# A change to a kernel

A Trainium2 kernel in Tile for eight cores. Each change is traced through the code before it is run; then its result is given, and at the end why.

## The inputs

From the reference program:

~~~python
D_MODEL = 1024
BATCH = 1
SEQ = 2048
DEPTH = 1
D_MIX = 2 * D_MODEL
M_WIDTH = D_MIX // 2
M_HEADS = 4
M_HD = M_WIDTH // M_HEADS
M_CHUNK = 64
CONV_K = 4
A_WIDTH = D_MIX - M_WIDTH
A_HEADS = 8
A_VHD = A_WIDTH // A_HEADS
A_QKD = A_VHD // 2
Q_BLOCK = 128
N_BUCKETS = 32
MAX_DIST = 128
EPS = 1e-6
SPLIT_SIZES = (M_WIDTH, M_WIDTH, M_WIDTH, M_WIDTH, M_WIDTH, M_HEADS, M_HEADS,
               A_WIDTH, A_WIDTH, A_WIDTH, A_WIDTH)
D_IN = 5 * M_WIDTH + 2 * M_HEADS + 4 * A_WIDTH
kernel_name = "hymba_mlstm_diffattn_hybrid"
_drawn_inputs = setup_float32
def setup_float32(seed: int = 0) -> dict:
    key = jax.random.key(0)
    ks = jax.random.split(key, 20)
    f32 = jnp.float32
    nrm = lambda k, s: jax.random.normal(k, s, f32)
    return {
        "x": nrm(ks[0], (BATCH, SEQ, D_MODEL)),
        "c": nrm(ks[1], (BATCH, D_MODEL)),
        "norm_w": 1.0 + 0.02 * nrm(ks[2], (DEPTH, D_MODEL)),
        "w_ada": 0.3 * D_MODEL ** -0.5 * nrm(ks[3], (DEPTH, D_MODEL, 3 * D_MODEL)),
        "b_ada": 0.01 * nrm(ks[4], (DEPTH, 3 * D_MODEL)),
        "w_in": D_MODEL ** -0.5 * nrm(ks[5], (DEPTH, D_MODEL, D_IN)),
        "b_i": 0.1 * nrm(ks[6], (DEPTH, M_HEADS)),
        "b_f": jnp.linspace(3.0, 6.0, M_HEADS, dtype=f32)[None, :] + 0.1 * nrm(ks[7], (DEPTH, M_HEADS)),
        "conv_q_w": CONV_K ** -0.5 * nrm(ks[8], (DEPTH, CONV_K, M_WIDTH)),
        "conv_k_w": CONV_K ** -0.5 * nrm(ks[9], (DEPTH, CONV_K, M_WIDTH)),
        "m_norm_w": 1.0 + 0.02 * nrm(ks[10], (DEPTH, M_WIDTH)),
        "lambda_q1": 0.1 * nrm(ks[11], (DEPTH, A_QKD)),
        "lambda_k1": 0.1 * nrm(ks[12], (DEPTH, A_QKD)),
        "lambda_q2": 0.1 * nrm(ks[13], (DEPTH, A_QKD)),
        "lambda_k2": 0.1 * nrm(ks[14], (DEPTH, A_QKD)),
        "a_norm_w": 1.0 + 0.02 * nrm(ks[15], (DEPTH, A_VHD)),
        "rel_bias": 0.5 * nrm(ks[16], (N_BUCKETS, A_HEADS)),
        "w_out": D_MIX ** -0.5 * nrm(ks[17], (DEPTH, D_MIX, D_MODEL)),
        "final_norm_w": 1.0 + 0.02 * nrm(ks[18], (D_MODEL,)),
    }
def setup_float32(seed=0):
    import zlib
    import numpy as np
    out = dict(_drawn_inputs(seed))
    spreads = {}
    factors = {'norm_w': 8.0,
     'b_ada': 8.0,
     'b_i': 200.0,
     'b_f': 2.739,
     'conv_q_w': 4.28,
     'conv_k_w': 4.174,
     'm_norm_w': 150.683,
     'lambda_q1': 6.966,
     'lambda_k1': 8.0,
     'lambda_q2': 8.0,
     'lambda_k2': 8.0,
     'a_norm_w': 120.134,
     'rel_bias': 5.043,
     'final_norm_w': 25.344}
    for name, (base, spread) in spreads.items():
        noise = np.random.default_rng([zlib.crc32(name.encode()), seed]).standard_normal(out[name].shape)
        drawn = base * np.exp(spread * noise) if base else spread * noise
        out[name] = __import__('jax').numpy.asarray(drawn.astype(out[name].dtype))
    for name, factor in factors.items():
        out[name] = (out[name] * factor).astype(out[name].dtype)
    return out
def setup_inputs():
    return {k: jnp.asarray(v).astype(jnp.bfloat16) for k, v in setup_float32(0).items()}
~~~

## The kernel

This version passes the check below. Parts that the changes do not touch are left out, as marked.

~~~python
import numpy as np
import ml_dtypes
import concourse.bass as bass
from concourse import mybir
from concourse.kernels.custom_comms.mesh import tile_mesh_allgather_device, tile_mesh_alltoall_device
F32 = mybir.dt.float32
BF = mybir.dt.bfloat16
FH = mybir.dt.float16
AF = mybir.ActivationFunctionType
ALU = mybir.AluOpType
AX = mybir.AxisListType
G8 = [list(range(8))]
LN64 = float(np.log(64.0))
def input_shard_spec():
    c8 = ("core_a", "core_b", "hbm")
    h4 = ("core_a", "core_b")
    return {
        "w_ada": (None, None, c8),
        "b_ada": (None, c8),
        "b_i": (None, h4),
        "b_f": (None, h4),
        "conv_q_w": (None, None, c8),
        "conv_k_w": (None, None, c8),
        "rel_bias": (None, c8),
    }
def _consts():
# ... lines 27 to 34 left out
    oh = np.zeros((33, 383), np.float32)
# ... lines 36 to 41 left out
    pair = np.tile(np.eye(64, dtype=np.float32), (2, 2))
    return ident, tri, anti, mask, np.ascontiguousarray(oh[:, ::-1]), pair
def kernel(tc, ins, outs):
# ... lines 45 to 51 left out
    val_d = nc.dram_tensor("val_d", [383], FH, kind="Internal")
# ... lines 53 to 57 left out
    with ExitStack() as es:
        OV = es.enter_context(tc.tile_pool(name="over", bufs=1))
        P = es.enter_context(tc.tile_pool(name="keep", bufs=1))
        R = es.enter_context(tc.tile_pool(name="rot", bufs=2))
        PS = es.enter_context(tc.tile_pool(name="ps", bufs=2, space=bass.MemoryType.PSUM))
        K = 1024
        RB = 56 * K
        RC = 88 * K
        def ov(shape, dt, name, off):
            return OV.tile(shape, dt, name=name, offset=off)
        def sbk():
            return PS.tile([128, 512], F32, name="sbk", tag="sbk", bufs=4)
        def mid():
            return PS.tile([128, 512], F32, name="mid", tag="mid")
        def sm():
            return PS.tile([128, 512], F32, name="sm", tag="sm")
        rows = P.tile([16, 128], BF, name="rows")
# ... lines 75 to 78 left out
        cf = P.tile([128, 384], F32, name="cf")
        nc.scalar.dma_start(out=cf[:], in_=c_f32[:, :])
        identf, tri, pairm = cf[:, 0:128], cf[:, 128:256], cf[:, 256:384]
        bada = P.tile([3, 128], BF, name="bada")
        nc.scalar.dma_start(out=bada[:], in_=ins["b_ada"][0].rearrange("(j p) -> j p", p=128))
        ch = P.tile([128, 256], FH, name="ch")
# ... lines 85 to 87 left out
        def xload(q):
            nc.sync.dma_start(out=xt[q][:], in_=x[512 * q : 512 * q + 512, :].rearrange("(a p) d -> p a d", p=128))
        xload(0)
        neghalf = P.tile([128, 16], F32, name="neghalf")
        nc.gpsimd.memset(neghalf[:], -0.5)
        onesr = P.tile([1, 128], F32, name="onesr")
        nc.gpsimd.memset(onesr[:], 1.0)
        ones2 = P.tile([128, 128], F32, name="ones2")
        nc.gpsimd.memset(ones2[:], 1.0)
        thc = P.tile([8, 128], F32, name="thc")
        nc.scalar.activation(out=thc[:], in_=rows[0:8, :], func=AF.Tanh, scale=0.5)
        sc8 = P.tile([16, 128], F32, name="sc8")
# ... lines 100 to 103 left out
        cT = P.tile([128, 8], FH, name="cT")
        nc.vector.tensor_scalar(out=cT[:], in0=pt[:, 0:8], scalar1=0.5, scalar2=None, op0=ALU.mult)
        nwT = P.tile([128, 8], F32, name="nwT")
        nc.vector.tensor_copy(out=nwT[:], in_=pt[:, 8:16])
        badf = P.tile([3, 128], F32, name="badf")
# ... lines 109 to 111 left out
        bcol = P.tile([128, 3], F32, name="bcol")
# ... lines 113 to 117 left out
        own = P.tile([128, 3], F32, name="own")
# ... lines 119 to 121 left out
        agin = P.tile([3, 128], F32, name="agin")
# ... lines 123 to 128 left out
        md = P.tile([128, 24], F32, name="md")
        nc.vector.tensor_copy(out=md[:], in_=pg[:, 0:24])
        shiftT = md[:, 0:8]
        gT = P.tile([128, 8], F32, name="gT")
# ... lines 133 to 136 left out
        def wload(dst, src, n):
            nc.sync.dma_start(out=w[:, :, dst : dst + n], in_=w_in[:, :, bass.ds(src, n)])
        wload(0, pid * 128, 128)
        wload(128, pid * 128 + 1024, 128)
        cb = P.tile([128, 256], BF, name="cb")
        nc.sync.dma_start(out=cb[:], in_=c_bf[:, :])
        identb, maskb = cb[:, 0:128], cb[:, 128:256]
        cw = P.tile([4, 256], BF, name="cw")
# ... lines 145 to 153 left out
        lamr = P.tile([1, 4, 64], BF, name="lamr")
        for i, k in enumerate(("lambda_q1", "lambda_q2", "lambda_k1", "lambda_k2")):
            nc.sync.dma_start(out=lamr[:, i, :], in_=ins[k][:, :])
        oh = ov([33, 383], F32, "oh", 54 * K + 256)
        nc.sync.dma_start(out=oh[:], in_=c_oh[:, :])
        rbb = P.tile([32, 1], BF, name="rbb")
        nc.sync.dma_start(out=rbb[:], in_=ins["rel_bias"][:, :])
        nwr = P.tile([9, 128], BF, name="nwr")
        nc.sync.dma_start(out=nwr[0:8, :], in_=ins["m_norm_w"][0].rearrange("(k p) -> k p", p=128))
        nc.sync.dma_start(out=nwr[8:9, :], in_=ins["a_norm_w"][:, :])
        gbr = P.tile([1, 2], BF, name="gbr")
# ... lines 165 to 175 left out
        def rstat(q):
            ss = R.tile([128, 4], F32, name="ss")
# ... lines 178 to 184 left out
            rs = R.tile([128, 4], F32, name="rs")
            nc.gpsimd.tensor_scalar(out=ss[:], in0=ss[:], scalar1=1.0 / 1024, scalar2=1e-6, op0=ALU.mult, op1=ALU.add)
            nc.gpsimd.tensor_tensor(out=rs[:], in0=ss[:], in1=neghalf[:, 0:4], op=ALU.pow)
            dg = R.tile([128, 4, 128], FH, name="dgx", bufs=4)
# ... lines 189 to 191 left out
        def hgen(a, b):
            for cch in range(a, b):
                dg = dgs[cch] if cch in dgs else rstat(cch)
                for k in range(8):
                    ph = mid()
                    for t in range(4):
                        nc.tensor.matmul(ph[:, t * 128 : t * 128 + 128], xt[cch][:, t, k * 128 : k * 128 + 128], dg[:, t, :], start=True, stop=True)
                    dst = hT[:, k, cch * 512 : cch * 512 + 512]
                    if k % 2:
                        nc.vector.tensor_scalar(out=dst, in0=ph[:], scalar1=gT[:, k : k + 1], scalar2=shiftT[:, k : k + 1], op0=ALU.mult, op1=ALU.add)
                    else:
                        nc.scalar.activation(out=dst, in_=ph[:], func=AF.Identity, scale=gT[:, k : k + 1], bias=shiftT[:, k : k + 1])
                    yield 512
        qks, vms = {}, {}
        halo = P.tile([128, 2, 4], BF, name="halo")
        nc.gpsimd.memset(halo[:], 0.0)
        aq = P.tile([128, 2048], FH, name="aq")
        kz = [P.tile([128, 2048], FH, name=f"kz{m}") for m in range(2)]
        nc.gpsimd.memset(kz[0][64:128, :], 0.0)
        nc.gpsimd.memset(kz[1][0:64, :], 0.0)
        va = P.tile([128, 16, 128], FH, name="va")
        ga = P.tile([128, 16, 128], BF, name="ga")
        gat = P.tile([128, 16, 2], F32, name="gat")
        stA = P.tile([128, 8, 388], BF, name="stA", tag="stA")
        stB = P.tile([64, 8, 388], BF, name="stB")
        stD = P.tile([64, 8, 388], BF, name="stD")
        stages = {0: stA, 1: stB, 2: stD}
        for t_ in (stA, stB, stD):
            nc.gpsimd.memset(t_[:, :, 257:258], 0.0)
            nc.gpsimd.memset(t_[:, :, 387:388], 0.0)
        ALL = slice(0, 128)
        def dests(c):
            if c < 8:
                return [(ALL, stA, c)]
            st = stB if c < 12 else stD
            return [(slice(64 * h, 64 * h + 64), st, 2 * (c % 4) + h) for h in range(2)]
        dgc = P.tile([128, 8, 128], BF, name="dgc")
        def pgates(a, b):
            for tp in range(a, b):
                yield from pgate(tp)
        def pg_late():
            yield from pgates(4, 8)
            yield from gates()
        def pgate(tp):
# ... lines 236 to 244 left out
            ta = R.tile([128, 2, 128], BF, name="ta")
# ... lines 246 to 249 left out
        def proj(cch):
            tk = slice(cch * 512, cch * 512 + 512)
            qk = OV.tile([128, 4, 512], BF, name="qk", offset=RC, bufs=3)
            own = R.tile([128, 2, 512], BF, name="qko")
            vm = R.tile([128, 4, 129], BF, name="vm", bufs=3)
# ... lines 255 to 257 left out
            def conv(j):
                y = mid()
                for tp in range(4):
                    nc.tensor.matmul(y[:], dgc[:, 4 * j + tp, :], raws[j][:, 1 + tp : 513 + tp], start=(tp == 0), stop=(tp == 3))
                th = R.tile([128, 512], BF, name="cth", bufs=2)
                nc.scalar.activation(out=th[:], in_=y[:], func=AF.Tanh, scale=0.5)
                nc.vector.scalar_tensor_tensor(out=own[:, j, :], in0=th[:], scalar=1.0, in1=y[:], op0=ALU.add, op1=ALU.mult)
            def group(col):
                ph = mid()
                for k in range(8):
                    nc.tensor.matmul(ph[:], w[:, k, col : col + 128], hT[:, k, tk], start=(k == 0), stop=(k == 7))
                    if k % 2 and k < 7:
                        yield 1024
                return ph
            for j in range(2):
                ph = yield from group(j * 128)
                raw = R.tile([128, 516], BF, name="raw", bufs=2)
# ... lines 275 to 291 left out
            def exchange():
                evq = ov([128, 8, 1024], BF, f"evq{cch}", RB)
                tile_mesh_allgather_device(tc, evq[:], own[:].rearrange("p a b -> p (a b)"), "R p f -> S p R f", replica_groups=G8)
                nc.sync.dma_start(out=qk[:].rearrange("p a b -> p (a b)"), in_=evq[:, bass.ds(hid * 2, 2), :].rearrange("p a b -> p (a b)"))
# ... lines 296 to 300 left out
            for t in range(4):
# ... lines 302 to 309 left out
                tz = R.tile([128, 256], BF, name="tz")
                nc.scalar.activation(out=tz[:], in_=pb[:, 128:384], func=AF.Tanh, scale=0.5)
                u = R.tile([128, 128], BF, name="u")
                nc.vector.scalar_tensor_tensor(out=u[:], in0=tz[:, 128:256], scalar=1.0, in1=pb[:, 256:384], op0=ALU.add, op1=ALU.mult)
                for ps_, st, b in dests(tt):
                    nc.vector.scalar_tensor_tensor(out=st[:, b, 258:386], in0=tz[ps_, 0:128], scalar=1.0, in1=u[ps_, :], op0=ALU.add, op1=ALU.mult)
                yield 1024
        def segs_of(qb):
            ke = (qb + 1) * 128
            return [(s0, min(s0 + 512, ke)) for s0 in range(0, ke, 512)]
        def s_unit(qb, st, si, m):
# ... lines 321 to 332 left out
            pp = R.tile([128, 512], FH, name="pp", bufs=16)
# ... lines 334 to 336 left out
        def s_start(qb):
            return {
                "nm": R.tile([128, 2, 4], F32, name="nm", bufs=3),
                "l": R.tile([128, 2, 4], F32, name="l", bufs=3),
                "p": {},
            }
        def s_end(qb, st):
            ns = len(segs_of(qb))
            nm, l = st["nm"], st["l"]
            cf_ = R.tile([128, 2, 4], F32, name="cf_", bufs=3)
            if ns == 1:
                nc.vector.reciprocal(out=cf_[:, :, 0], in_=l[:, :, 0])
                nc.vector.tensor_tensor(out=cf_[:, :, 0], in0=cf_[:, :, 0], in1=lamv[:], op=ALU.mult)
            else:
                mm = R.tile([128, 2], F32, name="mm")
                nc.vector.tensor_reduce(out=mm[:], in_=nm[:, :, 0:ns], axis=AX.X, op=ALU.min)
                ee = R.tile([128, 2, 4], F32, name="ee")
                nc.vector.tensor_tensor(out=ee[:, :, 0:ns], in0=mm[:].unsqueeze(2).to_broadcast([128, 2, ns]), in1=nm[:, :, 0:ns], op=ALU.subtract)
                nc.scalar.activation(out=ee[:, :, 0:ns], in_=ee[:, :, 0:ns], func=AF.Exp)
                nc.vector.tensor_tensor(out=l[:, :, 0:ns], in0=l[:, :, 0:ns], in1=ee[:, :, 0:ns], op=ALU.mult)
                lt = R.tile([128, 2], F32, name="lt")
                nc.vector.tensor_reduce(out=lt[:], in_=l[:, :, 0:ns], axis=AX.X, op=ALU.add)
                nc.vector.reciprocal(out=lt[:], in_=lt[:])
                nc.vector.tensor_tensor(out=lt[:], in0=lt[:], in1=lamv[:], op=ALU.mult)
                nc.vector.tensor_tensor(out=cf_[:, :, 0:ns], in0=ee[:, :, 0:ns], in1=lt[:].unsqueeze(2).to_broadcast([128, 2, ns]), op=ALU.mult)
            dg = R.tile([128, 2, 4, 128], FH, name="dga")
            for m in range(2):
                for si in range(ns):
                    nc.vector.tensor_scalar(out=dg[:, m, si, :], in0=identh, scalar1=cf_[:, m, si : si + 1], scalar2=None, op0=ALU.mult)
            st["dg"] = dg
            st["po"] = None
        def w_unit(qb, st, g):
            s0, s1 = segs_of(qb)[g]
            n = s1 - s0
            pw = mid()
            for i in range(n // 128):
                for m in range(2):
                    nc.tensor.matmul(pw[:, i * 128 : i * 128 + 128], st["p"][m, g][:, i * 128 : i * 128 + 128], st["dg"][:, m, g, :], start=(m == 0), stop=(m == 1))
            wt = R.tile([128, 512], FH, name="wt", bufs=3)
            nc.scalar.copy(out=wt[:, 0:n], in_=pw[:, 0:n])
            st["wt", g] = wt
            return 2 * n
        def av_unit(qb, st, g):
# ... lines 380 to 386 left out
            if s1 == (qb + 1) * 128:
                sq = R.tile([128, 128], BF, name="sqa")
                s2 = R.tile([128, 1], F32, name="s2")
                nc.scalar.activation(out=sq[:], in_=po[:, 0:128], func=AF.Square, accum_out=s2[:])
                for ps_, stg, b in dests(qb):
                    nc.vector.tensor_tensor(out=stg[:, b, 0:128], in0=po[ps_, 0:128], in1=ga[ps_, qb, :], op=ALU.mult)
                    nc.vector.tensor_copy(out=stg[:, b, 386:387], in_=s2[ps_, :])
            return s1 - s0
        LAG = 2
        def attn_all():
            wq, avq, step = [], [], 0
            def pop_w():
                qb, st, g, ready = wq.pop(0)
                avq.append((qb, st, g))
                return w_unit(qb, st, g)
            for qb in range(16):
                st = s_start(qb)
                ns = len(segs_of(qb))
                for si in range(ns):
                    yield s_unit(qb, st, si, 0)
                    if wq and wq[0][3] <= step:
                        yield pop_w()
                    yield s_unit(qb, st, si, 1)
                    if len(avq) > 1 or (avq and not (wq and wq[0][3] <= step)):
                        yield av_unit(*avq.pop(0))
                    step += 1
                s_end(qb, st)
                wq += [(qb, st, g, step + LAG) for g in range(ns)]
                if qb in (3, 7, 11, 13):
                    yield -1
            while wq or avq:
                if wq:
                    yield pop_w()
                if len(avq) > 1 or not wq:
                    yield av_unit(*avq.pop(0))
            yield -1
        gg = {}
        def gates():
            li = P.tile([128, 16], F32, name="li")
            nc.vector.tensor_scalar(out=li[:], in0=gat[:, :, 0], scalar1=sconst[:, 26:27], scalar2=None, op0=ALU.add)
            f = P.tile([128, 16], F32, name="f")
            nc.vector.tensor_scalar(out=f[:], in0=gat[:, :, 1], scalar1=sconst[:, 27:28], scalar2=None, op0=ALU.add)
            e = P.tile([128, 16], F32, name="e")
# ... lines 430 to 432 left out
            lf = P.tile([128, 16], F32, name="lf")
# ... lines 434 to 438 left out
            tot = P.tile([128, 16], F32, name="tot")
            nc.vector.tensor_copy(out=tot[:], in_=pc[:, 16:32])
            inc = P.tile([128, 17], F32, name="inc")
            nc.vector.memset(inc[:, 0:1], 0.0)
            nc.vector.tensor_tensor_scan(out=inc[:, 1:17], data0=ones2[:, 0:16], data1=tot[:], initial=0.0, op0=ALU.mult, op1=ALU.add)
            B = P.tile([128, 16], F32, name="B")
            nc.vector.tensor_tensor(out=B[:], in0=pc[:, 0:16], in1=inc[:, 0:16], op=ALU.add)
            a = P.tile([128, 16], F32, name="a")
# ... lines 447 to 450 left out
            aT = P.tile([16, 128], F32, name="aT")
            nc.vector.tensor_copy(out=aT[:], in_=pa[0:16, 0:128])
            cm = P.tile([16, 128], F32, name="cm")
# ... lines 454 to 457 left out
            cr = P.tile([1, 16], F32, name="cr")
            nc.vector.tensor_copy(out=cr[:], in_=pb_[0:1, 0:16])
            mr = P.tile([1, 17], F32, name="mr")
# ... lines 461 to 465 left out
            mpc = P.tile([16, 1], F32, name="mpc")
            nc.vector.tensor_copy(out=mpc[:], in_=pd[0:16, 0:1])
            Mt = P.tile([128, 128], BF, name="Mt")
            nc.gpsimd.memset(Mt[:], 0.0)
            nc.vector.tensor_scalar(out=Mt[0:16, :], in0=cm[:], scalar1=mpc[:], scalar2=None, op0=ALU.max)
            Mtf = P.tile([16, 128], F32, name="Mtf")
            nc.vector.tensor_copy(out=Mtf[:], in_=Mt[0:16, :])
            mrb = P.tile([1, 17], BF, name="mrb")
            nc.vector.tensor_copy(out=mrb[:], in_=mr[:])
            mrf = P.tile([1, 17], F32, name="mrf")
# ... lines 476 to 480 left out
            Mc = P.tile([128, 33], F32, name="Mc")
            nc.vector.tensor_copy(out=Mc[:], in_=pe_[:, 0:33])
            M, Mp, Me = Mc[:, 0:16], Mc[:, 16:32], Mc[:, 17:33]
            ex = P.tile([128, 4, 16], F32, name="ex")
# ... lines 485 to 489 left out
            ab = P.tile([128, 16], F32, name="ab")
            nc.vector.tensor_scalar(out=ab[:], in0=a[:], scalar1=-LN64, scalar2=None, op0=ALU.add)
            nidb = P.tile([128, 16], BF, name="nidb")
            nc.vector.tensor_scalar(out=nidb[:], in0=identb[:, 0:16], scalar1=-1.0, scalar2=None, op0=ALU.mult)
            gg.update(wq=ex[:, 0, :], dec=ex[:, 1, :], ws=ex[:, 2, :], em=ex[:, 3, :], ab=ab, Mt=Mt, nidb=nidb)
        C = P.tile([128, 258], F32, name="C")
        nc.gpsimd.memset(C[:], 0.0)
        cbf = [None]
        def m_head(c):
# ... lines 499 to 509 left out
            D = R.tile([128, 128], BF, name="D")
            nc.scalar.activation(out=D[:], in_=pd[:, 0:128], func=AF.Exp, bias=gg["ab"][:, c : c + 1])
            W = R.tile([128, 128], BF, name="W")
            nc.vector.tensor_tensor(out=W[:], in0=pd[:, 128:256], in1=D[:], op=ALU.mult)
            kw = None
            if c < 15:
                kw = R.tile([128, 256], BF, name="kw")
                nc.scalar.activation(out=kw[:], in_=pk, func=AF.Copy, scale=gg["ws"][:, c : c + 1])
            return W, kw
        def m_body(c, W, kw):
            tk = slice(c % 4 * 128, c % 4 * 128 + 128)
            qk = [qks[c // 4][:, j, :] for j in range(4)]
            vm = vms[c // 4][:, c % 4, :]
            pn = sm()
            if c:
                for d in range(2):
                    nc.tensor.matmul(pn[:, 129:258], qk[2 * d][:, tk], cbf[0][:, d * 129 : d * 129 + 129], start=(d == 0), stop=(d == 1))
            nc.tensor.matmul(pn[:, 0:129], W[:], vm, start=True, stop=True)
            if c:
                tmp = R.tile([128, 129], F32, name="tmp")
                nc.scalar.activation(out=tmp[:], in_=pn[:, 129:258], func=AF.Copy, scale=gg["wq"][:, c : c + 1])
            for ps_, st, b in dests(c):
                if c:
                    nc.vector.tensor_tensor(out=st[:, b, 128:257], in0=pn[ps_, 0:129], in1=tmp[ps_, :], op=ALU.add)
                else:
                    nc.vector.tensor_copy(out=st[:, b, 128:257], in_=pn[ps_, 0:129])
                den = st[:, b, 256:257]
                nc.vector.scalar_tensor_tensor(out=den, in0=den, scalar=-1.0, in1=den, op0=ALU.mult, op1=ALU.max)
                nc.vector.tensor_tensor(out=den, in0=den, in1=gg["em"][ps_, c : c + 1], op=ALU.max)
        def m_state(c, kw):
            vm = vms[c // 4][:, c % 4, :]
            pC = sm()
            for d in range(2):
                nc.tensor.matmul(pC[:, d * 129 : d * 129 + 129], kw[:, d * 128 : d * 128 + 128], vm, start=True, stop=True)
            nc.vector.scalar_tensor_tensor(out=C[:], in0=C[:], scalar=gg["dec"][:, c : c + 1], in1=pC[:, 0:258], op0=ALU.mult, op1=ALU.add)
            cn = R.tile([128, 258], BF, name="cn")
            nc.scalar.copy(out=cn[:], in_=C[:])
            return cn
        def mlstm4(cch):
            heads = {}
            for c in range(4 * cch, 4 * cch + 5):
                if c < 4 * cch + 4:
                    heads[c] = m_head(c)
                    yield 768
                p = c - 1
                if p >= 4 * cch:
                    W, kw = heads.pop(p)
                    cn = m_state(p, kw) if p < 15 else None
                    yield 258
                    m_body(p, W, kw)
                    cbf[0] = cn
                    yield 387
        gbc, gbc2 = ov([128, 1024], F32, "gbc", 44 * K), ov([128, 512], F32, "gbc2", 52 * K)
        fnw, fnw2 = ov([128, 1024], BF, "fnw", 50 * K), ov([128, 512], BF, "fnw2", 54 * K)
        xrA, xrB = ov([128, 1024], BF, "xrA", 48 * K), ov([128, 512], BF, "xrB", 55 * K)
        xrD = P.tile([128, 512], BF, name="xrD")
        T0 = {0: 0, 1: 1024, 2: 1536}
        acts = {}
        def outconst():
            nc.sync.dma_start(out=fnw[:], in_=ins["final_norm_w"][:].partition_broadcast(128))
            nc.sync.dma_start(out=xrA[:], in_=x[bass.ds(pid * 128, 128), :])
            for pc, xr in ((1, xrB), (2, xrD)):
                for h in range(2):
                    nc.sync.dma_start(out=xr[64 * h : 64 * h + 64, :], in_=x[bass.ds(pid * 64 + T0[pc], 64), 512 * h : 512 * h + 512])
            gcol = md[:, 16:24]
            for hf in range(2):
                pgb = mid()
                for j in range(4):
                    nc.tensor.matmul(pgb[:, j * 128 : j * 128 + 128], gcol[:, 4 * hf + j : 4 * hf + j + 1].to_broadcast([128, 128]), identf, start=True, stop=True)
                nc.vector.tensor_copy(out=gbc[:, hf * 512 : hf * 512 + 512], in_=pgb[:])
                hs, pp_ = slice(hf * 512, hf * 512 + 512), slice(64 * hf, 64 * hf + 64)
                nc.vector.tensor_copy(out=gbc2[pp_, :], in_=gbc[pp_, hs])
                nc.vector.tensor_copy(out=fnw2[pp_, :], in_=fnw[pp_, hs])
        def a2a(pc):
            T = 64 if pc else 128
            act = ov([T, 8, 388], BF, f"act{pc}", RC + 8 * K)
            tile_mesh_alltoall_device(tc, act[:], stages[pc][:], replica_groups=G8)
            acts[pc] = act
        def outp(pc):
            T = 64 if pc else 128
            act = acts[pc]
            num, den, gmv = act[:, :, 128:256], act[:, 0:8:2, 256], act[:, :, 258:386]
            ssq = act[:, :, 386]
            v = R.tile([T, 12], F32, name=f"v{T}")
            nc.vector.tensor_scalar(out=v[:, 4:12], in0=ssq, scalar1=1.0 / 128, scalar2=1e-6, op0=ALU.mult, op1=ALU.add)
            bst = R.tile([T, 8, 6], F32, name=f"bst{T}")
            mv = R.tile([T, 4, 2], F32, name=f"mv{T}")
            for b in range(8):
                nc.vector.bn_stats(out=bst[:, b, :], in_=num[:, b, :])
            for h in range(4):
                nc.vector.bn_aggr(out=mv[:, h, :], in_=bst[:, 2 * h : 2 * h + 2, :])
            d2 = R.tile([T, 4], F32, name=f"d2{T}")
            nc.vector.tensor_tensor(out=d2[:], in0=den, in1=den, op=ALU.mult)
            nc.vector.scalar_tensor_tensor(out=v[:, 0:4], in0=d2[:], scalar=1e-6, in1=mv[:, :, 1], op0=ALU.mult, op1=ALU.add)
            rr = R.tile([T, 12], F32, name=f"rr{T}")
            nc.gpsimd.tensor_tensor(out=rr[:], in0=v[:], in1=neghalf[0:T, 0:12], op=ALU.pow)
            aT_ = ov([128, 16, T], BF, f"aT{pc}", 32 * K)
            for b in range(8):
                nc.scalar.activation(out=act[:, b, 0:128], in_=act[:, b, 0:128], func=AF.Copy, scale=rr[:, 4 + b : 5 + b])
            for h in range(4):
                nc.vector.tensor_scalar(out=num[:, 2 * h : 2 * h + 2, :], in0=num[:, 2 * h : 2 * h + 2, :], scalar1=mv[:, h, 0:1], scalar2=rr[:, h : h + 1], op0=ALU.subtract, op1=ALU.mult)
                nc.vector.tensor_tensor(out=num[:, 2 * h : 2 * h + 2, :], in0=num[:, 2 * h : 2 * h + 2, :], in1=gmv[:, 2 * h : 2 * h + 2, :], op=ALU.mult)
            yield 1
            for g in (1, 0):
                pk = PS.tile([128, 8, T], BF, name="pk2", tag="mid")
                for j in range(8):
                    nc.tensor.transpose(pk[:, j, :], act[:, j, 128 - 128 * g : 256 - 128 * g], identb[0:T, 0:T])
                    if j == 3:
                        yield 512
                if g:
                    nc.scalar.activation(out=aT_[:, 8:16, :], in_=pk[:], func=AF.Copy, scale=wsc[:, 8:9])
                else:
                    nc.vector.tensor_tensor(out=aT_[:, 0:8, :], in0=pk[:], in1=wsc[:, 0:8].unsqueeze(2).to_broadcast([128, 8, T]), op=ALU.mult)
                yield 512
            order = list(range(8, 16)) + list(range(8))
            zs = R.tile([128, 2], F32, name="zs")
            if T == 128:
                z = ov([128, 1024], F32, f"z{pc}", 36 * K)
                for hf in range(2):
                    py = mid()
                    hs = slice(hf * 512, hf * 512 + 512)
                    for i, kt in enumerate(order):
                        nc.tensor.matmul(py[:], aT_[:, kt, :], (wom if kt < 8 else woa)[:, kt % 8, hs], start=(i == 0), stop=(i == 15))
                        if i % 2:
                            yield 1024
                    nc.vector.tensor_tensor(out=z[:, hs], in0=py[:], in1=gbc[:, hs], op=ALU.mult)
                    nc.vector.tensor_tensor(out=z[:, hs], in0=z[:, hs], in1=xrA[:, hs], op=ALU.add)
                zj = ov([128, 1024], BF, f"zj{pc}", 42 * K)
                nc.scalar.activation(out=zj[:], in_=z[:], func=AF.Square, accum_out=zs[:, 0:1])
                tot = zs[:, 0:1]
            else:
                z = ov([128, 512], F32, f"z{pc}", 36 * K)
                py = mid()
                for i, kt in enumerate(order):
                    for hf in range(2):
                        nc.tensor.matmul(py[64 * hf : 64 * hf + 64, :], aT_[:, kt, :], (wom if kt < 8 else woa)[:, kt % 8, hf * 512 : hf * 512 + 512], start=(i == 0), stop=(i == 15))
                    if i % 2:
                        yield 1024
                nc.vector.tensor_tensor(out=z[:], in0=py[:], in1=gbc2[:], op=ALU.mult)
                nc.vector.tensor_tensor(out=z[:], in0=z[:], in1=(xrB if pc == 1 else xrD)[:], op=ALU.add)
                zj = ov([128, 512], BF, f"zj{pc}", 42 * K)
                nc.scalar.activation(out=zj[:], in_=z[:], func=AF.Square, accum_out=zs[:, 0:1])
                pz = sm()
                nc.tensor.matmul(pz[:, 0:1], pairm, zs[:, 0:1], start=True, stop=True)
                tot = pz[:, 0:1]
            nc.vector.tensor_scalar(out=zs[:, 1:2], in0=tot, scalar1=1.0 / 1024, scalar2=1e-6, op0=ALU.mult, op1=ALU.add)
            zr = R.tile([128, 1], F32, name="zr")
            nc.gpsimd.tensor_tensor(out=zr[:], in0=zs[:, 1:2], in1=neghalf[:, 0:1], op=ALU.pow)
            zo = ov([T, 1024], BF, f"zo{pc}", 40 * K)
            if T == 128:
                nc.vector.scalar_tensor_tensor(out=zo[:], in0=z[:], scalar=zr[:], in1=fnw[:], op0=ALU.mult, op1=ALU.mult)
            else:
                for hf in range(2):
# ... lines 663 to 666 left out
            nc.sync.dma_start(out=out[0, T0[pc] : T0[pc] + 8 * T, :].rearrange("(r p) d -> p r d", p=T), in_=ev[:])
        def run(streams):
            live = [[g, tot, 0] for g, tot in streams]
            while live:
                it = min(live, key=lambda v: v[2] / v[1])
                c = next(it[0], None)
                if c is None or c < 0:
                    live.remove(it)
                else:
                    it[2] += c
        def chain(*gs):
            for g in gs:
                yield from g
        def a2a_gen(pc):
            a2a(pc)
            yield 1
        def outconst_gen():
            outconst()
            yield 1024
        run([(hgen(0, 1), 1)])
        sconst = P.tile([128, 28], F32, name="sconst")
        def conv_consts():
            pcb = PS.tile([128, 1024], BF, name="pcb", tag="sm")
            for j in range(2):
                nc.tensor.transpose(pcb[:, 4 * j : 4 * j + 4], cw[:, 128 * j : 128 * j + 128], identb[0:4, 0:4])
            nc.vector.tensor_copy(out=sconst[:, 0:8], in_=pcb[:, 0:8])
            for i in range(8):
                nc.vector.tensor_scalar(out=dgc[:, i, :], in0=identb, scalar1=sconst[:, i : i + 1], scalar2=None, op0=ALU.mult)
# ... lines 695 to 698 left out
        nwf = P.tile([9, 128], F32, name="nwf")
        nc.vector.tensor_copy(out=nwf[:], in_=nwr[:])
        nc.tensor.transpose(pcw[:, 16:25], nwf[:], identf[0:9, 0:9])
        lp = P.tile([1, 2, 64], F32, name="lp")
        nc.vector.tensor_tensor(out=lp[:], in0=lamr[:, 0:2, :], in1=lamr[:, 2:4, :], op=ALU.mult)
        ls = P.tile([1, 8], F32, name="ls")
# ... lines 705 to 711 left out
        lamv = P.tile([128, 2], F32, name="lamv")
        nc.vector.memset(lamv[:], 1.0)
        nc.vector.tensor_copy(out=lamv[:, 1:2], in_=sconst[:, 25:26])
        rbx = P.tile([33, 1], F32, name="rbx")
# ... lines 716 to 719 left out
        vrow = P.tile([1, 383], FH, name="vrow")
        nc.vector.tensor_copy(out=vrow[:], in_=pv[0:1, 0:383])
        nc.scalar.dma_start(out=val_d[:].unsqueeze(0), in_=vrow[:])
        bt = P.tile([128, 256], FH, name="bt")
        nc.scalar.dma_start(out=bt[:], in_=bass.AP(val_d, 0, [[1, 128], [1, 256]]))
        wsc = P.tile([128, 9], F32, name="wsc")
# ... lines 726 to 731 left out
        late[0]()
        att = attn_all()
        cost = [5 * 128 * (qb + 1) + 512 for qb in range(16)]
        atot = [sum(cost[a:b]) for a, b in ((0, 4), (4, 8), (8, 12), (12, 14), (14, 16))]
        run([(att, atot[0]), (chain(hgen(2, 4), pgates(0, 8), gates()), 40000), (proj(1), 39000)])
        woa = ov([128, 8, 1024], BF, "woa", RB + 16 * K)
        w_out = ins["w_out"][0].rearrange("(k p) n -> p k n", p=128)
        nc.sync.dma_start(out=woa[:], in_=w_out[:, 8:16, :])
        run([(att, atot[1]), (chain(mlstm4(0), mlstm4(1)), 11400), (proj(2), 39000)])
        run([(att, atot[2]), (mlstm4(2), 5700), (proj(3), 39000)])
        wom = ov([128, 8, 1024], BF, "wom", RB)
        nc.sync.dma_start(out=wom[:], in_=w_out[:, 0:8, :])
        a2a(0)
        run([(att, atot[3]), (mlstm4(3), 4500), (chain(outconst_gen(), outp(0)), 20000)])
        a2a(1)
        run([(att, atot[4]), (outp(1), 9500)])
        a2a(2)
        run([(outp(2), 1)])
~~~

## The check

Each version is built for the chip and then run in the instruction-level simulator with its race detector on. The run must end, and the outputs must be finite and agree with the reference within bounds. A version can fail by a data race, a semaphore race, a deadlock, NaN or inf, wrong values, a read of memory that it has not written, or a refusal by the build. The simulator fills memory that was never written with NaN and refuses most reads of bytes that still belong to an earlier tile. Tile gives a tile its slot at its first write; tiles of one tag take their slots in the order in which the code first writes them, while other ready work may be reordered; a deadlock over slots is found when the kernel is built.

## Change 1, to the kernel above

~~~diff
--- before.py
+++ after.py
@@ -61,8 +61,8 @@
         R = es.enter_context(tc.tile_pool(name="rot", bufs=2))
         PS = es.enter_context(tc.tile_pool(name="ps", bufs=2, space=bass.MemoryType.PSUM))
         K = 1024
-        RB = 56 * K
-        RC = 88 * K
+        RB = 56 * K + 512
+        RC = 88 * K + 512
         def ov(shape, dt, name, off):
             return OV.tile(shape, dt, name=name, offset=off)
         def sbk():
@@ -154,7 +154,7 @@
         lamr = P.tile([1, 4, 64], BF, name="lamr")
         for i, k in enumerate(("lambda_q1", "lambda_q2", "lambda_k1", "lambda_k2")):
             nc.sync.dma_start(out=lamr[:, i, :], in_=ins[k][:, :])
-        oh = ov([33, 383], F32, "oh", 54 * K + 256)
+        oh = ov([33, 383], F32, "oh", 54 * K)
         nc.sync.dma_start(out=oh[:], in_=c_oh[:, :])
         rbb = P.tile([32, 1], BF, name="rbb")
         nc.sync.dma_start(out=rbb[:], in_=ins["rel_bias"][:, :])
@@ -212,19 +212,16 @@
         va = P.tile([128, 16, 128], FH, name="va")
         ga = P.tile([128, 16, 128], BF, name="ga")
         gat = P.tile([128, 16, 2], F32, name="gat")
-        stA = P.tile([128, 8, 388], BF, name="stA", tag="stA")
-        stB = P.tile([64, 8, 388], BF, name="stB")
-        stD = P.tile([64, 8, 388], BF, name="stD")
-        stages = {0: stA, 1: stB, 2: stD}
-        for t_ in (stA, stB, stD):
-            nc.gpsimd.memset(t_[:, :, 257:258], 0.0)
-            nc.gpsimd.memset(t_[:, :, 387:388], 0.0)
-        ALL = slice(0, 128)
+        TP = {0: 128, 1: 64, 2: 64}
+        stm = {pc: P.tile([TP[pc], 8, 258], BF, name=f"stm{pc}") for pc in range(3)}
+        sta = {pc: P.tile([TP[pc], 8, 130], BF, name=f"sta{pc}") for pc in range(3)}
+        for pc in range(3):
+            nc.gpsimd.memset(stm[pc][:, :, 129:130], 0.0)
+            nc.gpsimd.memset(sta[pc][:, :, 129:130], 0.0)
         def dests(c):
             if c < 8:
-                return [(ALL, stA, c)]
-            st = stB if c < 12 else stD
-            return [(slice(64 * h, 64 * h + 64), st, 2 * (c % 4) + h) for h in range(2)]
+                return [(slice(0, 128), 0, c)]
+            return [(slice(64 * h, 64 * h + 64), 1 if c < 12 else 2, 2 * (c % 4) + h) for h in range(2)]
         dgc = P.tile([128, 8, 128], BF, name="dgc")
         def pgates(a, b):
             for tp in range(a, b):
@@ -311,8 +308,8 @@
                 nc.scalar.activation(out=tz[:], in_=pb[:, 128:384], func=AF.Tanh, scale=0.5)
                 u = R.tile([128, 128], BF, name="u")
                 nc.vector.scalar_tensor_tensor(out=u[:], in0=tz[:, 128:256], scalar=1.0, in1=pb[:, 256:384], op0=ALU.add, op1=ALU.mult)
-                for ps_, st, b in dests(tt):
-                    nc.vector.scalar_tensor_tensor(out=st[:, b, 258:386], in0=tz[ps_, 0:128], scalar=1.0, in1=u[ps_, :], op0=ALU.add, op1=ALU.mult)
+                for ps_, pc, b in dests(tt):
+                    nc.vector.scalar_tensor_tensor(out=stm[pc][:, b, 130:258], in0=tz[ps_, 0:128], scalar=1.0, in1=u[ps_, :], op0=ALU.add, op1=ALU.mult)
                 yield 1024
         def segs_of(qb):
             ke = (qb + 1) * 128
@@ -388,11 +385,12 @@
                 sq = R.tile([128, 128], BF, name="sqa")
                 s2 = R.tile([128, 1], F32, name="s2")
                 nc.scalar.activation(out=sq[:], in_=po[:, 0:128], func=AF.Square, accum_out=s2[:])
-                for ps_, stg, b in dests(qb):
-                    nc.vector.tensor_tensor(out=stg[:, b, 0:128], in0=po[ps_, 0:128], in1=ga[ps_, qb, :], op=ALU.mult)
-                    nc.vector.tensor_copy(out=stg[:, b, 386:387], in_=s2[ps_, :])
+                for ps_, pc, b in dests(qb):
+                    nc.vector.tensor_tensor(out=sta[pc][:, b, 0:128], in0=po[ps_, 0:128], in1=ga[ps_, qb, :], op=ALU.mult)
+                    nc.vector.tensor_copy(out=sta[pc][:, b, 128:129], in_=s2[ps_, :])
             return s1 - s0
         LAG = 2
+        hooks = {}
         def attn_all():
             wq, avq, step = [], [], 0
             def pop_w():
@@ -412,7 +410,9 @@
                     step += 1
                 s_end(qb, st)
                 wq += [(qb, st, g, step + LAG) for g in range(ns)]
-                if qb in (3, 7, 11, 13):
+                if qb in hooks:
+                    hooks[qb]()
+                if qb in (3, 7, 11):
                     yield -1
             while wq or avq:
                 if wq:
@@ -528,12 +528,13 @@
             if c:
                 tmp = R.tile([128, 129], F32, name="tmp")
                 nc.scalar.activation(out=tmp[:], in_=pn[:, 129:258], func=AF.Copy, scale=gg["wq"][:, c : c + 1])
-            for ps_, st, b in dests(c):
+            for ps_, pc, b in dests(c):
+                st = stm[pc]
                 if c:
-                    nc.vector.tensor_tensor(out=st[:, b, 128:257], in0=pn[ps_, 0:129], in1=tmp[ps_, :], op=ALU.add)
+                    nc.vector.tensor_tensor(out=st[:, b, 0:129], in0=pn[ps_, 0:129], in1=tmp[ps_, :], op=ALU.add)
                 else:
-                    nc.vector.tensor_copy(out=st[:, b, 128:257], in_=pn[ps_, 0:129])
-                den = st[:, b, 256:257]
+                    nc.vector.tensor_copy(out=st[:, b, 0:129], in_=pn[ps_, 0:129])
+                den = st[:, b, 128:129]
                 nc.vector.scalar_tensor_tensor(out=den, in0=den, scalar=-1.0, in1=den, op0=ALU.mult, op1=ALU.max)
                 nc.vector.tensor_tensor(out=den, in0=den, in1=gg["em"][ps_, c : c + 1], op=ALU.max)
         def m_state(c, kw):
@@ -559,11 +560,12 @@
                     m_body(p, W, kw)
                     cbf[0] = cn
                     yield 387
-        gbc, gbc2 = ov([128, 1024], F32, "gbc", 44 * K), ov([128, 512], F32, "gbc2", 52 * K)
-        fnw, fnw2 = ov([128, 1024], BF, "fnw", 50 * K), ov([128, 512], BF, "fnw2", 54 * K)
-        xrA, xrB = ov([128, 1024], BF, "xrA", 48 * K), ov([128, 512], BF, "xrB", 55 * K)
+        gbc, gbc2 = ov([128, 1024], F32, "gbc", 44 * K), ov([128, 512], F32, "gbc2", RC + 6 * K)
+        fnw, fnw2 = ov([128, 1024], BF, "fnw", RC + 4 * K), ov([128, 512], BF, "fnw2", RC + 8 * K)
+        xrA, xrB = ov([128, 1024], BF, "xrA", 48 * K), ov([128, 512], BF, "xrB", RC + 9 * K)
         xrD = P.tile([128, 512], BF, name="xrD")
         T0 = {0: 0, 1: 1024, 2: 1536}
+        AOFF = {0: 50 * K + 256, 1: RC + 10 * K, 2: 50 * K + 256}
         acts = {}
         def outconst():
             nc.sync.dma_start(out=fnw[:], in_=ins["final_norm_w"][:].partition_broadcast(128))
@@ -580,47 +582,100 @@
                 hs, pp_ = slice(hf * 512, hf * 512 + 512), slice(64 * hf, 64 * hf + 64)
                 nc.vector.tensor_copy(out=gbc2[pp_, :], in_=gbc[pp_, hs])
                 nc.vector.tensor_copy(out=fnw2[pp_, :], in_=fnw[pp_, hs])
+        def a2a_m(pc):
+            T = TP[pc]
+            actm = ov([T, 8, 258], BF, f"actm{pc}", AOFF[pc])
+            tile_mesh_alltoall_device(tc, actm[:], stm[pc][:], replica_groups=G8)
+            acts[pc, "m"] = actm
+        def a2a_a(pc):
+            T = TP[pc]
+            acta = ov([T, 8, 130], BF, f"acta{pc}", AOFF[pc] + 4128)
+            tile_mesh_alltoall_device(tc, acta[:], sta[pc][:], replica_groups=G8)
+            acts[pc, "a"] = acta
         def a2a(pc):
-            T = 64 if pc else 128
-            act = ov([T, 8, 388], BF, f"act{pc}", RC + 8 * K)
-            tile_mesh_alltoall_device(tc, act[:], stages[pc][:], replica_groups=G8)
-            acts[pc] = act
-        def outp(pc):
-            T = 64 if pc else 128
-            act = acts[pc]
-            num, den, gmv = act[:, :, 128:256], act[:, 0:8:2, 256], act[:, :, 258:386]
-            ssq = act[:, :, 386]
-            v = R.tile([T, 12], F32, name=f"v{T}")
-            nc.vector.tensor_scalar(out=v[:, 4:12], in0=ssq, scalar1=1.0 / 128, scalar2=1e-6, op0=ALU.mult, op1=ALU.add)
+            a2a_m(pc)
+            a2a_a(pc)
+        def rsqrt(out_, in_):
+            nc.scalar.activation(out=out_, in_=in_, func=AF.Ln)
+            nc.scalar.activation(out=out_, in_=out_, func=AF.Exp, scale=-0.5)
+        def out_m(pc):
+            T, act = TP[pc], acts[pc, "m"]
+            num, den, gmv = act[:, :, 0:128], act[:, 0:8:2, 128], act[:, :, 130:258]
             bst = R.tile([T, 8, 6], F32, name=f"bst{T}")
             mv = R.tile([T, 4, 2], F32, name=f"mv{T}")
             for b in range(8):
                 nc.vector.bn_stats(out=bst[:, b, :], in_=num[:, b, :])
             for h in range(4):
                 nc.vector.bn_aggr(out=mv[:, h, :], in_=bst[:, 2 * h : 2 * h + 2, :])
-            d2 = R.tile([T, 4], F32, name=f"d2{T}")
-            nc.vector.tensor_tensor(out=d2[:], in0=den, in1=den, op=ALU.mult)
-            nc.vector.scalar_tensor_tensor(out=v[:, 0:4], in0=d2[:], scalar=1e-6, in1=mv[:, :, 1], op0=ALU.mult, op1=ALU.add)
-            rr = R.tile([T, 12], F32, name=f"rr{T}")
-            nc.gpsimd.tensor_tensor(out=rr[:], in0=v[:], in1=neghalf[0:T, 0:12], op=ALU.pow)
-            aT_ = ov([128, 16, T], BF, f"aT{pc}", 32 * K)
+            v = R.tile([T, 4], F32, name=f"v{T}")
+            nc.vector.tensor_tensor(out=v[:], in0=den, in1=den, op=ALU.mult)
+            nc.vector.scalar_tensor_tensor(out=v[:], in0=v[:], scalar=1e-6, in1=mv[:, :, 1], op0=ALU.mult, op1=ALU.add)
+            rr = R.tile([T, 4], F32, name=f"rr{T}")
+            rsqrt(rr[:], v[:])
+            for h in range(4):
+                nb = num[:, 2 * h : 2 * h + 2, :]
+                nc.vector.tensor_scalar(out=nb, in0=nb, scalar1=mv[:, h, 0:1], scalar2=rr[:, h : h + 1], op0=ALU.subtract, op1=ALU.mult)
+                nc.vector.tensor_tensor(out=nb, in0=nb, in1=gmv[:, 2 * h : 2 * h + 2, :], op=ALU.mult)
+            yield 1
+            aT_ = ov([128, 8, T], BF, f"aTm{pc}", 32 * K)
+            pk = PS.tile([128, 8, T], BF, name="pk2", tag="mid")
+            for j in range(8):
+                nc.tensor.transpose(pk[:, j, :], num[:, j, :], identb[0:T, 0:T])
+                if j == 3:
+                    yield 512
+            nc.vector.tensor_tensor(out=aT_[:], in0=pk[:], in1=wsc[:, 0:8].unsqueeze(2).to_broadcast([128, 8, T]), op=ALU.mult)
+            acts[pc, "mT"] = aT_
+            yield 512
+        def out_a(pc):
+            T, act = TP[pc], acts[pc, "a"]
+            va_ = R.tile([T, 8], F32, name=f"va{T}")
+            nc.vector.tensor_scalar(out=va_[:], in0=act[:, :, 128], scalar1=1.0 / 128, scalar2=1e-6, op0=ALU.mult, op1=ALU.add)
+            rsqrt(va_[:], va_[:])
             for b in range(8):
-                nc.scalar.activation(out=act[:, b, 0:128], in_=act[:, b, 0:128], func=AF.Copy, scale=rr[:, 4 + b : 5 + b])
-            for h in range(4):
-                nc.vector.tensor_scalar(out=num[:, 2 * h : 2 * h + 2, :], in0=num[:, 2 * h : 2 * h + 2, :], scalar1=mv[:, h, 0:1], scalar2=rr[:, h : h + 1], op0=ALU.subtract, op1=ALU.mult)
-                nc.vector.tensor_tensor(out=num[:, 2 * h : 2 * h + 2, :], in0=num[:, 2 * h : 2 * h + 2, :], in1=gmv[:, 2 * h : 2 * h + 2, :], op=ALU.mult)
+                ab = act[:, b, 0:128]
+                if b % 2:
+                    nc.scalar.activation(out=ab, in_=ab, func=AF.Copy, scale=va_[:, b : b + 1])
+                else:
+                    nc.vector.tensor_scalar(out=ab, in0=ab, scalar1=va_[:, b : b + 1], scalar2=None, op0=ALU.mult)
             yield 1
-            for g in (1, 0):
-                pk = PS.tile([128, 8, T], BF, name="pk2", tag="mid")
-                for j in range(8):
-                    nc.tensor.transpose(pk[:, j, :], act[:, j, 128 - 128 * g : 256 - 128 * g], identb[0:T, 0:T])
-                    if j == 3:
-                        yield 512
-                if g:
-                    nc.scalar.activation(out=aT_[:, 8:16, :], in_=pk[:], func=AF.Copy, scale=wsc[:, 8:9])
-                else:
-                    nc.vector.tensor_tensor(out=aT_[:, 0:8, :], in0=pk[:], in1=wsc[:, 0:8].unsqueeze(2).to_broadcast([128, 8, T]), op=ALU.mult)
-                yield 512
+            aT_ = ov([128, 8, T], BF, f"aTa{pc}", 34 * K)
+            pk = PS.tile([128, 8, T], BF, name="pk2", tag="mid")
+            for j in range(8):
+                nc.tensor.transpose(pk[:, j, :], act[:, j, 0:128], identb[0:T, 0:T])
+                if j == 3:
+                    yield 512
+            nc.scalar.activation(out=aT_[:], in_=pk[:], func=AF.Copy, scale=wsc[:, 8:9])
+            acts[pc, "aT"] = aT_
+            yield 512
+        def py_mm(pc, py, part, first, last):
+            T = TP[pc]
+            aT_, wx = (acts[pc, "mT"], wom) if part == "m" else (acts[pc, "aT"], woa)
+            for kt in range(8):
+                for hf in range(2):
+                    nc.tensor.matmul(py[64 * hf : 64 * hf + 64, :], aT_[:, kt, :], wx[:, kt, hf * 512 : hf * 512 + 512], start=(first and kt == 0), stop=(last and kt == 7))
+                if kt % 2:
+                    yield 1024
+        pys = {}
+        def out_m2():
+            yield from out_m(2)
+            pys[2] = sm()
+            yield from py_mm(2, pys[2], "m", True, False)
+        def out_a2():
+            yield from out_a(2)
+            yield from py_mm(2, pys[2], "a", False, True)
+            yield from out_z(2, pys[2])
+        def outp(pc):
+            yield from out_m(pc)
+            yield from out_a(pc)
+            if pc == 0:
+                yield from out_z(0, None)
+            else:
+                py = mid()
+                yield from py_mm(pc, py, "m", True, False)
+                yield from py_mm(pc, py, "a", False, True)
+                yield from out_z(pc, py)
+        def out_z(pc, py):
+            T = TP[pc]
             order = list(range(8, 16)) + list(range(8))
             zs = R.tile([128, 2], F32, name="zs")
             if T == 128:
@@ -629,7 +684,8 @@
                     py = mid()
                     hs = slice(hf * 512, hf * 512 + 512)
                     for i, kt in enumerate(order):
-                        nc.tensor.matmul(py[:], aT_[:, kt, :], (wom if kt < 8 else woa)[:, kt % 8, hs], start=(i == 0), stop=(i == 15))
+                        aT_, wx = (acts[pc, "mT"], wom) if kt < 8 else (acts[pc, "aT"], woa)
+                        nc.tensor.matmul(py[:], aT_[:, kt % 8, :], wx[:, kt % 8, hs], start=(i == 0), stop=(i == 15))
                         if i % 2:
                             yield 1024
                     nc.vector.tensor_tensor(out=z[:, hs], in0=py[:], in1=gbc[:, hs], op=ALU.mult)
@@ -639,12 +695,6 @@
                 tot = zs[:, 0:1]
             else:
                 z = ov([128, 512], F32, f"z{pc}", 36 * K)
-                py = mid()
-                for i, kt in enumerate(order):
-                    for hf in range(2):
-                        nc.tensor.matmul(py[64 * hf : 64 * hf + 64, :], aT_[:, kt, :], (wom if kt < 8 else woa)[:, kt % 8, hf * 512 : hf * 512 + 512], start=(i == 0), stop=(i == 15))
-                    if i % 2:
-                        yield 1024
                 nc.vector.tensor_tensor(out=z[:], in0=py[:], in1=gbc2[:], op=ALU.mult)
                 nc.vector.tensor_tensor(out=z[:], in0=z[:], in1=(xrB if pc == 1 else xrD)[:], op=ALU.add)
                 zj = ov([128, 512], BF, f"zj{pc}", 42 * K)
@@ -654,7 +704,7 @@
                 tot = pz[:, 0:1]
             nc.vector.tensor_scalar(out=zs[:, 1:2], in0=tot, scalar1=1.0 / 1024, scalar2=1e-6, op0=ALU.mult, op1=ALU.add)
             zr = R.tile([128, 1], F32, name="zr")
-            nc.gpsimd.tensor_tensor(out=zr[:], in0=zs[:, 1:2], in1=neghalf[:, 0:1], op=ALU.pow)
+            rsqrt(zr[:], zs[:, 1:2])
             zo = ov([T, 1024], BF, f"zo{pc}", 40 * K)
             if T == 128:
                 nc.vector.scalar_tensor_tensor(out=zo[:], in0=z[:], scalar=zr[:], in1=fnw[:], op0=ALU.mult, op1=ALU.mult)
@@ -732,18 +782,20 @@
         late[0]()
         att = attn_all()
         cost = [5 * 128 * (qb + 1) + 512 for qb in range(16)]
-        atot = [sum(cost[a:b]) for a, b in ((0, 4), (4, 8), (8, 12), (12, 14), (14, 16))]
+        atot = [sum(cost[a:b]) for a, b in ((0, 4), (4, 8), (8, 12), (12, 16))]
         run([(att, atot[0]), (chain(hgen(2, 4), pgates(0, 8), gates()), 40000), (proj(1), 39000)])
         woa = ov([128, 8, 1024], BF, "woa", RB + 16 * K)
         w_out = ins["w_out"][0].rearrange("(k p) n -> p k n", p=128)
         nc.sync.dma_start(out=woa[:], in_=w_out[:, 8:16, :])
         run([(att, atot[1]), (chain(mlstm4(0), mlstm4(1)), 11400), (proj(2), 39000)])
+        hooks[9] = lambda: a2a(0)
+        hooks[12] = lambda: a2a(1)
         run([(att, atot[2]), (mlstm4(2), 5700), (proj(3), 39000)])
         wom = ov([128, 8, 1024], BF, "wom", RB)
         nc.sync.dma_start(out=wom[:], in_=w_out[:, 0:8, :])
-        a2a(0)
-        run([(att, atot[3]), (mlstm4(3), 4500), (chain(outconst_gen(), outp(0)), 20000)])
-        a2a(1)
-        run([(att, atot[4]), (outp(1), 9500)])
-        a2a(2)
-        run([(outp(2), 1)])
+        def a2a_m2():
+            a2a_m(2)
+            yield 1
+        run([(att, atot[3]), (chain(mlstm4(3), a2a_m2()), 10000), (chain(outconst_gen(), outp(0), outp(1), out_m2()), 36500)])
+        a2a_a(2)
+        run([(out_a2(), 1)])
~~~

### Trace

1. Hunks in the diff's order.
   - `RB`, `RC` move up 512 bytes, and `oh` drops to 54K.
   - `stA/stB/stD` (388 columns) become `stm[pc]` (258) and `sta[pc]` (130). `dests` now returns a piece index.
   - The `proj` gate write moves to `stm[pc][:, b, 130:258]`. The `av_unit` tail moves to `sta[pc][:, b, 0:129]`.
   - `attn_all` gains `hooks`, called after `s_end`, and no longer yields -1 at qb 13.
   - `m_body` writes `stm` columns 0 to 128.
   - `gbc2`, `fnw`, `fnw2`, `xrB` move to RC+4K..RC+10K; `AOFF` places the receive buffers.
   - `a2a` splits into `a2a_m` and `a2a_a`; `outp` splits into `out_m`, `out_a`, `py_mm`, `out_z`. The GpSimd `pow` in these becomes ScalarE Ln then Exp.
   - The schedule issues `a2a(0)` at hook 9 and `a2a(1)` at hook 12. `pys[2] = sm()` is held across a run boundary.

2. Overlay bytes. `actm0` takes 8*258*2 = 4128 bytes and `acta0` takes 8*130*2 = 2080. From 50K+256 = 51456 they reach 55584 and 57664. `RB` is 57856, so `evq` and `wom` are clear of them. `oh` at 54K = 55296 ends at 56828, also below `RB`; its reads precede the runs. The declaration of `w` is not printed, so its upper end cannot be confirmed here. Nine 128-column groups plus two gates would be 1154*16 = 18464 bytes, which from 32K would end at 51232, below 51456.

3. Do the moved output constants hit a live `qk`? Each `qk` buffer is 4*512*2 = 4096 bytes, giving slots RC, RC+4K, RC+8K. Chunk groups 0, 1, 2, 3 use slots 0, 1, 2, 0. `fnw` and `gbc2` sit in slot 1, last read by `mlstm4(1)` in the second run. `fnw2`, `xrB` and the start of `actm1` sit in slot 2, last read by `mlstm4(2)` in the third run. `outconst` and hook 12 both come in the fourth run, and slot 0, which `mlstm4(3)` reads, is untouched.

4. Are all bytes of `stm` written before each exchange? Columns 0:129 come from `m_body`, column 129 from the memset, 130:258 from `proj`. For piece 0, chunks 0 to 7 are complete by the end of the second run (`chain(mlstm4(0), mlstm4(1))`, with `proj(1)` earlier). For piece 1, chunks 8 to 11 finish with `mlstm4(2)` in the third run. For piece 2, `a2a_m2` is chained behind `mlstm4(3)`. All covered.

5. Are all bytes of `sta[0]` written before hook 9? The write in `av_unit` happens only under `if s1 == (qb + 1) * 128`, so the last segment of each block decides. Segments per block: 1 for qb 0-3, 2 for 4-7, 3 for 8-11, 4 for 12-15. Each step pops at most one `w_unit` and at most one `av_unit`; a block's entries become ready at `step + LAG`, using the step after its last increment.
   - Steps 0-2: nothing ready. Steps 3, 4, 5, 6 handle blocks 0, 1, 2, 3, each w and av.
   - Step 7: head is 4_0, ready 8, so no pop.
   - Step 8 pops 4_0, without an av since 4_1 is also ready. Step 9 pops 4_1, av 4_0. Step 10: 5_0, av 4_1. Step 11: 5_1, av 5_0.
   - qb 8, steps 12-14: pops 6_0, 6_1, 7_0; avs 5_1, 6_0, 6_1.
   - qb 9, step 15: pop 7_1, av 7_0. Step 16: 8_0 is ready only at 17, so no pop, and av 7_1 runs. Step 17: pop 8_0, no av.
   
   Hook 9 follows step 17, and 7_1 ran at step 16. `a2a(0)` is complete in its source.

6. Same question for `sta[1]` and hook 12, which needs blocks 8 to 11, the last being 11_2.
   - qb 10, steps 18-20: pops 8_1, 8_2, 9_0; avs 8_0, 8_1, 8_2.
   - qb 11, steps 21-23: pops 9_1, 9_2, 10_0; avs 9_0, 9_1, 9_2.
   - qb 12, steps 24-27: pops 10_1, 10_2, 11_0, 11_1; avs 10_0, 10_1, 10_2, 11_0.
   
   After step 27, `wq` is [11_2] and `avq` is [11_1]. Then `s_end(12)` and `if qb in hooks: hooks[qb]()` run `a2a(1)`. Neither the weight unit nor the av unit of 11_2 has been written into the program.

7. Count check: 28 steps pass by the end of qb 12 (4+8+12+4). Idle steps are 0, 1, 2, 7, 16, so 23 pops occurred. Segments through block 11 number 4+8+12 = 24. The missing one is 11_2.

8. Consequence. `dests(11)` gives piece 1 and b = 2*(11 % 4)+h = 6 and 7. So `sta[1][:, 6:8, 0:129]` has no earlier writer: the memset touches only column 129, and pool `keep` has `bufs=1` with its own name. `tile_mesh_alltoall_device(tc, acta[:], sta[pc][:], ...)` reads all of it. Tile orders accesses by the order the code traces them, so the later `av_unit` is merely held behind this read; no dependency pulls it ahead. The old code issued `a2a(1)` after the qb 13 yield, at four steps later, when 11_2 had gone through at steps 28 and 29. That margin is removed.

9. Can something stop the build sooner? `pys[2]` holds one of two `sm` slots while the remaining `av_unit` calls may use the tag; the allocation in `av_unit` is not printed. The stationary group on it runs start at "m" kt 0 and continues in "a" without start, which the Trainium skill describes as accumulation where the bits are set. `acts` keys: `out_m2` starts near 29.7k of 36500, while `a2a_m2` is reached near 5.7k of 10000, so its key exists; hook 12 comes about a quarter through `att`, before `outp(1)` near 19.5k. Ln then Exp with scale -0.5 gives the inverse square root of positive inputs, legal on ScalarE.

10. Weighing. No printed line points to a build refusal or a slot cycle. The premature read of `sta[1]` blocks 6 and 7 is certain on every schedule, since it follows from trace order. Those bytes are NaN fill at the exchange and would spread through `acta1` into the output rows of piece 1; the first fault is the read of memory never written. The forecast is a failure of that kind.

Verdict before the run: it reads memory that it has not written, or goes out of bounds (chance of passing: 4 in 100).

### Result

The version read memory that it had not written, or went out of bounds.

~~~text
concourse.bass_interp.WorkerFailure: Worker process crashed during simulation: 1 (exit code 1)
Worker 1 raised RuntimeError: Attempt to read data for sbuf tensor sta1_252 (id: 49) accessed memory that's partially uninitialized
~~~

## Trying a fix

Steps 6 to 8 found this fault: `sta1_252`, reported by worker 1, is `sta[1]`, with blocks 6 and 7 unwritten when `hooks[12]` sends it. The send must follow `av_unit` of 11_2, traced at step 29; hook 13, after step 31, supplies that. Hook 9 already follows 7_1.

~~~diff
--- before.py
+++ after.py
@@ -790,5 +790,5 @@
         run([(att, atot[1]), (chain(mlstm4(0), mlstm4(1)), 11400), (proj(2), 39000)])
         hooks[9] = lambda: a2a(0)
-        hooks[12] = lambda: a2a(1)
+        hooks[13] = lambda: a2a(1)
         run([(att, atot[2]), (mlstm4(2), 5700), (proj(3), 39000)])
         wom = ov([128, 8, 1024], BF, "wom", RB)
~~~

At hook 13 every column of `sta[1]` has a writer traced earlier. Its likely cost position is 17280 of 39168, 0.44, before `outp(1)` at 19458 of 36500, 0.53, so the `acts` keys exist; `a2a_m2` follows at about 0.57. Receive bytes stay clear. The unseen risks are the `sm` slot held by `pys[2]`, the end of `w`, and value or semaphore faults that the crash hid; they look smaller than the gain. Chance of passing: 82 in 100.

The patched version passed the check.

The pass confirms that `hooks[13]` cures the fault; the patched version was not run on a chip. The patch moves both halves of `a2a(1)` one block later, though only `a2a_a(1)` had to follow the last `av_unit` of block 11. By step 4 `stm[1]` was complete before hook 12, so on the printed lines `a2a_m(1)` could have stayed there; that version was not run. The figure 17280 rests on the unprinted return value of `s_unit`, as its "likely" says. The run measured neither it nor the end of `w`.

## Why change 1 failed

The rule comes from the code: `av_unit` fills columns 0 to 128 of a block's `sta` entries only on the block's last segment, and `attn_all` runs that unit late, through `wq` and `avq`. The original was protected by the yield at qb 13, with `a2a(1)` called after that run.

A chip would be harmed (not run): cores 6 and 7 receive whatever SBUF held there, and their output rows of piece 1 are wrong.

The trace in hindsight. The forecast was right. Step 6 decided it, with step 7's independent count. Steps 5 to 8 hold on a recount, step 8's "steps 28 and 29" included, because 12_0 is ready only at 30.

Step 2's end of `w` was a guess on unprinted lines, marked as such. Step 9's slot doubt about `pys[2]` depended on the unprinted allocation in `av_unit`. Both stand unchanged in the patched version, which settles them as far as the check goes.

To carry over. When an exchange is moved into a hook inside a software-pipelined loop, count the units still queued at the hook, and confirm that the last segment of every block in the exchanged buffer has already been issued.
